# Encoder layer with mLSTM, latent attention and gated feed-forward for two sequences

A Trainium2 kernel in Tile, and a series of changes to it. Each change is traced through the code, then its result is given.

The kernel runs one encoder layer for two sequences of 512 tokens: a two-directional mLSTM branch, a latent attention branch with eight heads, a gated merge and a feed-forward part. Most products are formed from float32r high and low halves, and some of the wide projections use a seven-product block scheme. The attention loop goes over 16 units `u`, with four query blocks each: `score` fills a PSUM bank, `expo` writes a `p` tile, `turn` transposes it, and `weigh` multiplies by the values one pass later. Units below `EVEN` are normalised after `weigh` through `sums_row`; units 14 and 15 scale their `p` tiles in `even` before `turn`. While `pinned[0]` is true, V, S, E and GP each keep the order of the code, and Tile adds the waits between engines and for slots.

## The inputs

The reference program's inputs, by name, type and shape:

~~~text
x_prompt: float32 [1, 512, 1024]
x_sample: float32 [1, 512, 1024]
p_prompt: float32 [1, 1, 512, 256]
p_sample: float32 [1, 1, 512, 256]
g_mix: float32 [1, 1024]
w_in: float32 [1, 1024, 5712]
b_gate: float32 [1, 16]
conv_w: float32 [1, 5, 1024]
g_mhead: float32 [1, 1024]
w_mo: float32 [1, 1024, 1024]
g_q: float32 [1, 256]
w_uq: float32 [1, 256, 1536]
g_kv: float32 [1, 256]
w_ukv: float32 [1, 256, 2048]
w_ao: float32 [1, 1024, 1024]
w_out: float32 [1, 1024, 1024]
g_ffn: float32 [1, 1024]
w_gate: float32 [1, 1024, 2816]
w_up: float32 [1, 1024, 2816]
w_down: float32 [1, 2816, 1024]
w_ple: float32 [1, 256, 1024]
w_ple_gate: float32 [1, 1024, 1024]
g_final: float32 [1024]
~~~

## The kernel

This version passes the check below. Parts that the changes do not touch are left out, as marked.

~~~python
from contextlib import ExitStack
import concourse.bass as bass
import concourse.tile as tile
from concourse import mybir
from concourse._compat import with_exitstack
F32 = mybir.dt.float32
F32R = mybir.dt.float32r
I32 = mybir.dt.int32
AF = mybir.ActivationFunctionType
ALU = mybir.AluOpType
PSUM = bass.MemoryType.PSUM
DRAM = bass.MemoryType.DRAM
P = 128
T = 512
NB = T // P
G = 2
D = 1024
KD = D // P
MH = 4
AH = 8
FF = 2816
NF = FF // P
EPS = 1e-6
NEG = -1.0e30
MAGIC = 0x5F3759DF
FF_PARTS = [8, 8, 6]
COLS = dict(
# ... lines 28 to 30 left out
NCOL = 80
# ... lines 32 to 51 left out
FWD_OFF = [0, 4, 7, 9]
BWD_OFF = [0, 1, 3, 6]
@with_exitstack
def encoder_kernel(ctx: ExitStack, tc: tile.TileContext, a):
# ... lines 56 to 58 left out
        def __init__(self, e):
            self.e = e
        def __getattr__(self, name):
            f = getattr(self.e, name)
            if not pinned[0]:
                return f
            def call(*args, **kw):
                r = f(*args, **kw)
                tc.keep_in_program_order(r)
                return r
            return call
    V, S, E, GP = (Engine(e) for e in (nc.vector, nc.scalar, nc.tensor, nc.gpsimd))
    cp = ctx.enter_context(tc.tile_pool(name="const", bufs=1))
    sm = ctx.enter_context(tc.tile_pool(name="sm", bufs=1))
    dr = ctx.enter_context(tc.tile_pool(name="dr", bufs=1, space=DRAM))
    ids = [0]
    def nm(s):
        ids[0] += 1
        return f"{s}_{ids[0]}"
    class Slots:
        def __init__(self, name, side=None, **bufs):
            self.ctx = ExitStack()
            self.pool = self.ctx.enter_context(tc.tile_pool(name=name, bufs=1, side=side, reuse_waits="tile"))
            self.bufs = bufs
        def __call__(self, tag, n, dt=F32, shape=(P, T)):
            return self.pool.tile(list(shape), dt, name=nm(n), tag=tag, bufs=self.bufs[tag])
        def close(self):
            self.ctx.close()
    WP = Slots("WP", wst=2, whi=2, wlo=2)
    EV = Slots("EV", ch=2, bk=2)
    class Banks:
        def __init__(self, name, bufs, tags):
            self.ctx = ExitStack()
            self.pool = self.ctx.enter_context(tc.tile_pool(name=name, bufs=1, space=PSUM, reuse_waits="tile"))
            self.bufs = bufs
            self.tags = {n: t for t, ns in tags.items() for n in ns.split()}
        def __call__(self, n):
            t = self.tags[n]
            return self.pool.tile([P, T], F32, name=nm(n), tag=t, bufs=self.bufs[t])
    pb = [None]
    def banks(name, bufs, **tags):
        if pb[0]:
            pb[0].ctx.close()
        pb[0] = Banks(name, bufs, tags) if name else None
    def bank(n="mm"):
        return pb[0](n)
    banks("P1", dict(mm=3, sc=2, tp=2, bc=1), mm="mm", sc="sT nm", tp="ssc tpc vtp ht", bc="rbc")
    cols = cp.tile([P, NCOL], F32, name="cols")
    nc.sync.dma_start(cols, a["cols"])
    ident = cp.tile([P, P], F32, name="ident")
    def col(name, i=0):
        o = COLS[name][0] + i
        return cols[:, o : o + 1]
    one = cp.tile([P, 1], F32, name="one")
    GP.memset(one, 1.0)
    onesr = cp.tile([P, P], F32R, name="onesr")
    GP.tensor_copy(out=onesr, in_=one.to_broadcast([P, P]))
    ones = onesr.bitcast(F32)
    first = cp.tile([P, 1], F32, name="first")
    S.activation(out=first, in_=one, func=AF.Copy, scale=one)
    rcol = [cp.tile([P, 2 * NB], F32, name=f"rcol{g}") for g in range(G)]
    hg = cp.tile([P, 8], F32, name="hg")
    V.tensor_scalar(out=hg, in0=cols[:, 24:32], scalar1=0.5, scalar2=None, op0=ALU.mult)
    def lo_of(out, src, hi, e=V):
        e.tensor_tensor(out=out, in0=src, in1=hi.bitcast(F32), op=ALU.subtract)
    def split(src, sl, tag, n, e=V):
        hi = sl(tag, n + "h", F32R)
        S.copy(hi, src)
        lo = sl(tag, n + "l", F32R)
        lo_of(lo, src, hi, e)
        return hi, lo
# ... lines 130 to 151 left out
    def w8(name):
        return weight(a["w8"][W8[name]])
    def rsqrt(src, n, scale):
        w = 8 if n <= 8 else 32
        def tl(k, dt=F32, bufs=2):
            return sm.tile([P, w], dt, name=nm(k), tag=f"{k}{w}", bufs=1 if w != 8 or k in ("ri", "ru", "rv") else bufs)[:, :n]
# ... lines 158 to 177 left out
    def sumsq(pc, sqs, b0=0, nb=NB):
        for i in range(nb):
            for k, q in enumerate(sqs):
                E.matmul(
                    pc[:, 2 * i : 2 * i + 2], q[:, (b0 + i) * P : (b0 + i + 1) * P], ones[:, 0:2],
                    start=k == 0, stop=k == len(sqs) - 1,
                )
    def spread(r, diag, b0=0, nb=NB):
        rh = sm.tile([P, 8], F32R, name=nm("rh"), tag="rh", bufs=2)[:, 0 : 2 * nb]
        V.tensor_copy(out=rh, in_=r)
        rl = sm.tile([P, 8], F32, name=nm("rl"), tag="rl", bufs=2)[:, 0 : 2 * nb]
# ... lines 189 to 200 left out
    def spread_f32(r, b0=0, nb=NB, bn="rbc"):
        bc = bank(bn)
        for i in range(nb):
            E.matmul(
                bc[:, (b0 + i) * P : (b0 + i + 1) * P], r[:, 2 * i : 2 * i + 1].to_broadcast([P, P]), ident,
                start=True, stop=True,
            )
        return bc[:, b0 * P : (b0 + nb) * P]
    def rstd_bank(sqs, n, sl, keep=None, b0=0, nb=NB):
        pc = bank("ssc")
        sumsq(pc, sqs, b0, nb)
        r = rsqrt(pc[:, 0 : 2 * nb], 2 * nb, 1.0 / n)
        if keep is not None:
            V.tensor_copy(out=keep, in_=r)
        return spread(r, lambda: sl("tr", "diag", F32R), b0, nb)
    class SumSq:
        def __init__(self, sl, tag):
            self.sl, self.tag, self.sq = sl, tag, []
        def add(self, src, keep=False, tok=slice(0, T)):
            q = self.sl(self.tag, "sq")
            S.activation(out=q[:, tok], in_=src[:, tok], func=AF.Square)
            if self.sq and not keep:
                V.tensor_tensor(out=self.sq[0][:, tok], in0=self.sq[0][:, tok], in1=q[:, tok], op=ALU.add)
            else:
                self.sq.append(q)
        def rstd_bank(self, n, b0=0, nb=NB):
            return rstd_bank(self.sq, n, self.sl, None, b0, nb)
    def gsplit(src, gcol, sl, tag, n):
        hi = sl(tag, n + "h", F32R)
        S.activation(out=hi, in_=src, func=AF.Copy, scale=gcol)
        lo = sl(tag, n + "l", F32R)
        V.scalar_tensor_tensor(out=lo, in0=src, scalar=gcol, in1=hi.bitcast(F32), op0=ALU.mult, op1=ALU.subtract)
        return hi, lo
    LAT = Slots("LAT", "right", raw=8)
    H = Slots("H", h=32, rs=2)
    MC = Slots("MC", b1=2)
    X0 = Slots("X0", x=16, raw=2, tr=15)
    R = Slots("R", "right", r=12, tr=2)
# ... lines 239 to 249 left out
    def raw(bk, sl=LAT):
        t = sl("raw", "raw")
        S.copy(t, bk)
        return t
    def split_k(g, k):
        h[g].append(gsplit(xs[g][k], col("g_mix", k), H, "h", "h"))
# ... lines 256 to 273 left out
    def split_half(i, n):
        (hi, lo), c, st_ = parts[i], half[n], (wst, wq)[i]
        S.copy(hi[:, c], st_[:, c])
        lo_of(lo[:, c], st_[:, c], hi[:, c])
# ... lines 278 to 322 left out
    def hproj(w, g, out, bk=None):
        V.tensor_tensor(out=out, in0=rs1[g], in1=proj1(w, h[g]) if bk is None else bk, op=ALU.mult)
        return out
    gsd = [dr.tile([64, T], F32, name=f"gsd{g}") for g in range(G)]
    rid = [dr.tile([16, T], F32, name=f"rid{i}") for i in range(2)]
    lfd = dr.tile([16, T], F32, name="lfd")
# ... lines 329 to 342 left out
    nmd = dr.tile([64, T], F32, name="nmd")
    mcols = [MC.pool.tile([P, 5, NB, 2, 4], F32, name=f"mcols{g}") for g in range(G)]
    aug = MC.pool.tile([P, 2, NB, 2], F32, name="aug")
# ... lines 346 to 348 left out
    for d in range(2):
        m = MC.pool.tile([P, P], F32, name=f"mask{d}")
        nc.sync.dma_start(m, a["mask"][d])
        masks.append(m)
    def row(n):
        return R("r", n)[0:64]
    def dense(n):
        return R.pool.tile([P, 64], F32, name=n)
# ... lines 357 to 377 left out
    def flip(dst, src):
        V.tensor_copy(out=dst[0:32], in_=src[0:32])
        V.tensor_copy(out=dst[32:64], in_=src[32:64, ::-1])
# ... lines 381 to 389 left out
    A = [row(f"A{d}") for d in range(NB)]
    V.tensor_tensor(out=A[0], in0=ri, in1=b, op=ALU.subtract)
    M = row("M")
    mprev = sm.tile([64, 4], F32, name="mprev")
# ... lines 394 to 433 left out
    hzd = [[dr.tile([P, T], F32, name=f"hzd{g}_{c}") for c in range(8)] for g in range(G)]
    mst = [None] * MH
    def mlstm_proj(hd):
# ... lines 437 to 481 left out
        for g in range(G):
            (qh, ql), (kh, kl) = qk[g]
            st = []
            for j in range(NB):
# ... lines 486 to 490 left out
                s = M1("S", "st")
                S.activation(out=s, in_=bk, func=AF.Copy, scale=0.25 * P**-0.5)
                st.append(s)
            sts.append(st)
        to = [[None] * 2 for _ in range(G)]
        for c in range(2):
            w = w8(f"o{2 * hd + c}")
            for g in range(G):
                to[g][c] = hproj(w, g, M1("to", "to"))
                S.activation(out=to[g][c], in_=to[g][c], func=AF.Tanh, scale=0.5)
                hc = hg[:, 2 * hd + c : 2 * hd + c + 1]
                S.activation(out=to[g][c], in_=to[g][c], func=AF.Identity, scale=hc, bias=hc)
        mst[hd] = (sts, va, to)
    def mlstm_chain(hd, g):
# ... lines 505 to 507 left out
        ssq = sm.tile([P, NB], F32, name=nm("ssm"), tag="ssm", bufs=2)
        dn = sm.tile([P, 2 * NB], F32, name=nm("dn"), tag="dn", bufs=2)
        rc = sm.tile([P, 2 * NB], F32, name=nm("rc"), tag="rc", bufs=2)
        for d in range(2):
            rw = 32 * d + 4 * g + hd
            b0 = EV("bk", "b0")
            nc.sync.dma_start(b0, nmd[rw : rw + 1].to_broadcast([P, T]))
            b1 = MC("b1", "b1")
            GP.tensor_tensor(
                out=b1.rearrange("p (a b) -> p a b", a=NB), in0=b0.rearrange("p (a b) -> p a b", a=NB),
                in1=masks[d][:, None, :].to_broadcast([P, NB, P]), op=ALU.add,
            )
            w = M2("w", "w", F32, (P, 10 * P))
            phi = M2("ph", "ph", F32R, (P, 10 * P))
            plo = M2("pl", "pl", F32R, (P, 10 * P))
            offs = FWD_OFF if d == 0 else BWD_OFF
            for j in range(NB):
                blocks = range(j, NB) if d == 0 else range(0, j + 1)
                for n, i in enumerate(blocks):
                    src = b1 if i == j else b0
                    S.activation(
                        out=w[:, (offs[j] + n) * P : (offs[j] + n + 1) * P],
                        in_=src[:, i * P : (i + 1) * P],
                        func=AF.Exp,
                        bias=mcols[g][:, abs(i - j), j, d, hd : hd + 1],
                    )
# ... lines 534 to 538 left out
            for i in range(NB):
                js = list(range(0, i + 1)) if d == 0 else list(range(i, NB))
                bk = bank("nm")[:, 0:258]
                terms = []
                for j in js:
# ... lines 544 to 550 left out
                e = NB * d + i
                S.activation(out=dn[:, e : e + 1], in_=bk[:, 256:257], func=AF.Abs)
                V.tensor_scalar(
                    out=dn[:, e : e + 1], in0=dn[:, e : e + 1], scalar1=mcols[g][:, 4, i, d, hd : hd + 1],
                    scalar2=None, op0=ALU.max,
                )
                V.reciprocal(out=rc[:, e : e + 1], in_=dn[:, e : e + 1])
                if d == 0:
                    S.activation(out=hm[:, i, :], in_=bk[:, 0:256], func=AF.Copy, scale=rc[:, e : e + 1])
                else:
                    V.scalar_tensor_tensor(
                        out=hm[:, i, :], in0=bk[:, 0:256], scalar=rc[:, e : e + 1], in1=hm[:, i, :],
                        op0=ALU.mult, op1=ALU.add,
                    )
                    S.activation(out=bk[:, 0:256], in_=hm[:, i, :], func=AF.Square, accum_out=ssq[:, i : i + 1])
        rs = rsqrt(ssq, NB, 1.0 / 256)
        for i in range(NB):
# ... lines 568 to 575 left out
    def lat_norms():
        pairs = [(n, gn, g) for n, gn in (("ckv", "g_kv"), ("cq", "g_q")) for g in range(G)]
        pc = bank("ssc")
        for j, (n, gn, g) in enumerate(pairs):
            sq = [M1("tr", "sq") for _ in range(2)]
            for i in range(2):
                S.activation(out=sq[i], in_=early[f"{n}{i}", g], func=AF.Square)
            GP.tensor_tensor(out=sq[0], in0=sq[0], in1=sq[1], op=ALU.add)
            sumsq(pc[:, 8 * j : 8 * j + 8], sq[:1])
        ro = sm.tile([P, 32], F32, name="ro")
# ... lines 586 to 590 left out
        for j, (n, gn, g) in enumerate(pairs):
            c = slice(8 * j, 8 * j + 8)
            V.scalar_tensor_tensor(
                out=r[:, c], in0=r[:, c], scalar=SCALE if n == "cq" else 1.0, in1=rcol[g], op0=ALU.mult, op1=ALU.mult
            )
            bc = spread(r[:, c], lambda: M1("tr", "diag", F32R))
# ... lines 597 to 601 left out
        for g in range(G):
            if (hd, g) == LATN:
                lat_norms()
            mlstm_chain(hd, g)
        if hd < MH - 1:
            mlstm_proj(hd + 1)
    tmd = [[dr.tile([P, T], F32, name=f"tmd{g}_{c}") for c in range(KD)] for g in range(G)]
    tad = [[dr.tile([P, T], F32, name=f"tad{g}_{c}") for c in range(KD)] for g in range(G)]
    def merge_gate(name, dst, c):
        w = w8(f"{name}{c}")
        for g in range(G):
            t = hproj(w, g, EV("bk", "tg"))
            S.activation(out=t, in_=t, func=AF.Tanh, scale=0.5)
            nc.sync.dma_start(dst[g][c], t)
    bulk = [(n, d, c) for c in range(KD) for n, d in (("gm", tmd), ("ga", tad))]
    for _ in range(BULK[0]):
        merge_gate(*bulk.pop(0))
    M2.close()
    M1.close()
    MC.close()
    banks("P2", dict(pj=2, sc=3, tp=2, av=1), pj="mm pj", sc="sc", tp="pt", av="av")
    Q = Slots("Q", vt=2, rb=1, qkv=12, qst=4, p=3, ph=1, pl=1)
    QL = Slots("QL", lat=16)
    lat = {}
    for n in ("cq", "ckv"):
        lat[n] = [[split(early[f"{n}{i}", g], QL, "lat", n) for i in range(2)] for g in range(G)]
    LAT.close()
    AX = Slots("AX", "right", rt=4)
    vd = [[dr.tile([NB, P, T], F32, name=f"vd{g}{i}") for i in range(2)] for g in range(G)]
    def v_proj(half):
        st = WP("wst", "wst", F32, (P, 1024))
        nc.sync.dma_start(st, a["wv"][half])
        w = [split(st[:, k * T : (k + 1) * T], H, "h", "wv") for k in range(2)]
        for g in range(G):
            for i in range(NB):
                bk = bank(("mm", "sc")[i % 2])
                for k in range(2):
                    whi, wlo = w[k]
                    hi, lo = (x[:, i * P : (i + 1) * P] for x in lat["ckv"][g][k])
                    E.matmul(bk, hi, whi, start=k == 0, stop=False)
                    E.matmul(bk, lo, whi, start=False, stop=False)
                    E.matmul(bk, hi, wlo, start=False, stop=k == 1)
                t = H("h", "vst")
                S.copy(t, bk)
                nc.sync.dma_start(vd[g][half][i], t)
    ozd = [[dr.tile([P, T], F32, name=f"ozd{g}_{c}") for c in range(AH)] for g in range(G)]
    rsd = [[dr.tile([NB, P], F32, name=f"rsd{g}_{c}") for c in range(AH)] for g in range(G)]
    cos = Q.pool.tile([P, T], F32, name="cos")
    nc.sync.dma_start(cos, a["cos"])
    sin = Q.pool.tile([P, T], F32, name="sin")
    nc.sync.dma_start(sin, a["sin"])
    def rope_steps(t, s):
        for i in range(2):
            f, o = slice(64 * i, 64 * i + 64), slice(64 - 64 * i, 128 - 64 * i)
            yield V.tensor_tensor(out=s[o], in0=t[f], in1=sin[f], op=ALU.mult)
        yield V.tensor_tensor(out=t, in0=t, in1=cos, op=ALU.mult)
        yield V.tensor_tensor(out=t, in0=t, in1=s, op=ALU.add)
    kst = []
    for g in range(G):
# ... lines 661 to 665 left out
        kh = Q.pool.tile([P, T], F32R, name=f"kh{g}")
        kl = Q.pool.tile([P, T], F32R, name=f"kl{g}")
# ... lines 668 to 671 left out
    NU = len(halves_)
    was, wload, qn, kn, vn, vts, rots, rsteps, qst, att = ({} for _ in range(10))
    def wa_load(hd):
        wload[hd] = WP("wst", "wst", F32, (P, 1024))
        nc.sync.dma_start(wload[hd][:, 0:768], a["wa"][hd])
    QK, RO = slice(256, 768), slice(0, 256)
    def wa_hi(hd, c):
        if hd not in was:
            was[hd] = [WP(n, n, F32R, (P, 1024)) for n in ("whi", "wlo")]
        S.copy(was[hd][0][:, c], wload[hd][:, c])
    def wa_lo(hd, c):
        hi, lo = was[hd]
        lo_of(lo[:, c], wload[hd][:, c], hi[:, c])
    def wa_split(hd, c):
        wa_hi(hd, c)
        wa_lo(hd, c)
    def rot_proj(m, g):
        t, w = AX("rt", "rp"), AX("rt", "rs")
        S.copy(t, proj1(was[max(2 * m - 1, 0)], lat["cq"][g], 2, 0, "pj"))
        rots[m, g] = (t, w)
        rsteps[m, g] = rope_steps(t, w)
    def rot(m, g, n):
        for _ in range(n):
            next(rsteps[m, g])
    def rot_hi(m, g):
        t, w = rots[m, g]
        S.copy(w.bitcast(F32R), t)
    def rot_lo(m, g):
        t, w = rots[m, g]
        V.tensor_tensor(out=t.bitcast(F32R), in0=t, in1=w, op=ALU.subtract)
    def rot_put(m, g):
        t, w = rots[m, g]
        qst[m, g] = [Q("qst", "qs", F32R) for _ in range(2)]
        for i, st in enumerate(qst[m, g]):
            for b in range(4):
                f = 32 * i + 64 * (b // 2)
                nc.sync.dma_start(st.bitcast(F32)[32 * b : 32 * b + 32], (w, t)[b % 2][f : f + 32])
    def proj_hi(to, u, n, off):
        hd, g = halves_[u]
        bk = proj1(was[hd], lat[n][g], 2, off, "pj")
        hi = Q("qkv", "qh", F32R)
        S.copy(hi, bk)
        to[u] = (hi, Q("qkv", "ql", F32R), bk)
    def proj_lo(to, u):
        hi, lo, bk = to[u]
        lo_of(lo, bk, hi)
    def v_load(u):
        hd, g = halves_[u]
        vt = vts[u] = Q("vt", "avt")
        c = hd % 4 * P
        nc.sync.dma_start(vt.rearrange("p (a b) -> p a b", a=NB), vd[g][hd // 4].rearrange("a p c -> p a c")[:, :, c : c + P])
    def v_split(u):
        vn[u] = [Q("qkv", n, F32R) for n in ("vh", "vl")]
        S.copy(vn[u][0], vts[u])
        lo_of(vn[u][1], vts[u], vn[u][0], V if u == NU - 1 else GP)
    def score(u, i):
        hd, g = halves_[u]
        if i == 0:
            att[u] = dict(
                mx=sm.tile([P, NB], F32, name=nm("mx"), tag="mx", bufs=2),
                den=sm.tile([P, NB], F32, name=nm("den"), tag="den", bufs=2),
                rc=sm.tile([P, NB], F32, name=nm("rc4"), tag="rc4", bufs=1),
                bk={}, p={}, tp={},
            )
        x, c, q2 = att[u], slice(i * P, (i + 1) * P), qst[hd // 2, g][hd % 2]
        bk = x["bk"][i] = bank("sc")
        E.matmul(bk, qn[u][0][:, c], kn[u][0], start=True, stop=False)
        E.matmul(bk, qn[u][0][:, c], kn[u][1], start=False, stop=False)
        E.matmul(bk, q2[:, c], kst[g][0], start=False, stop=False)
        E.matmul(bk, q2[:, c], kst[g][1], start=False, stop=False)
        E.matmul(bk, qn[u][1][:, c], kn[u][0], start=False, stop=True)
        V.tensor_reduce(out=x["mx"][:, i : i + 1], in_=bk, axis=mybir.AxisListType.X, op=ALU.max, negate=True)
    def expo(u, i):
        x = att[u]
        p = x["p"][i] = Q("p", "p")
        S.activation(
            out=p, in_=x["bk"][i], func=AF.Exp, bias=x["mx"][:, i : i + 1], accum_out=x["den"][:, i : i + 1]
        )
    def even(u, i):
        x = att[u]
        V.reciprocal(out=x["rc"][:, i : i + 1], in_=x["den"][:, i : i + 1])
        V.tensor_scalar(out=x["p"][i], in0=x["p"][i], scalar1=x["rc"][:, i : i + 1], scalar2=None, op0=ALU.mult)
    def turn(u, i):
        x = att[u]
        if i == 0:
            x["ph"] = Q("ph", "aph", F32R, (P, NB, T))
            x["pl"] = Q("pl", "apl", F32R, (P, NB, T))
        tp = bank("pt")
        for j in range(NB):
            E.transpose(tp[:, j * P : (j + 1) * P], x["p"][i][:, j * P : (j + 1) * P], ident)
        x["tp"][i] = tp.rearrange("p (a b) -> p a b", a=NB)
        S.copy(x["ph"][:, :, i * P : (i + 1) * P], x["tp"][i])
    def turn_lo(u, i):
        x, c = att[u], slice(i * P, (i + 1) * P)
        lo_of(x["pl"][:, :, c], x["tp"][i], x["ph"][:, :, c])
    def sums_row(u):
        hd, g = halves_[u]
        x = att[u]
        tp = bank("pt")
        E.transpose(tp[0:NB, 0:P], x["rc"], ident)
        rb = x["rb"] = Q("rb", "rb")
        S.copy(rb[0:NB, 0:P], tp[0:NB, 0:P])
        GP.dma_start(rsd[g][hd], rb[0:NB, 0:P])
        GP.dma_start(rb, rsd[g][hd].rearrange("a p -> (a p)")[None, :].to_broadcast([P, T]))
    def weigh(u):
        x, (vh, vl) = att[u], vn[u]
        ob = x["ob"] = bank("av")
        for j in range(NB):
            c = slice(j * P, (j + 1) * P)
            E.matmul(ob, vh[:, c], x["ph"][:, j], start=j == 0, stop=False)
            E.matmul(ob, vl[:, c], x["ph"][:, j], start=False, stop=False)
        for j in range(NB):
            E.matmul(ob, vh[:, j * P : (j + 1) * P], x["pl"][:, j], start=False, stop=j == NB - 1)
    def weighed(u):
        hd, g = halves_[u]
        x = att[u]
        o = EV("ch", "oz")
        if u >= EVEN:
            S.copy(o, x["ob"])
        else:
            V.tensor_tensor(out=o, in0=x["ob"], in1=x["rb"], op=ALU.mult)
        GP.dma_start(ozd[g][hd], o)
    def load(src, sl=EV, tag="bk", n="ld"):
        t = sl(tag, n)
        nc.sync.dma_start(t, src)
        return t
    late = {}
    NAMES = ("P1", "P2", "P7", "P6", "P5", "Q4", "P3")
    def op(name, n, dt):
        return (H if name in ("P1", "P2", "P7", "P6") else late["OP"])("h", n, dt)
    class Ops:
        def __init__(self, raw, tmp, sums):
            self.raw, self.tmp, self.sums = raw, tmp, sums
            self.r, self.t, self.x = {}, {}, {}
        def get(self, n, k):
            if (n, k) not in self.r:
                self.r[n, k] = self.raw({"a": 0, "b": 1, "c": 0, "d": 1}[n], k + 4 * (n in "cd"))
            return self.r[n, k]
        def part(self, name, k):
            if name in ("P1", "P2", "P3"):
                return self.get({"P1": "a", "P2": "c", "P3": "d"}[name], k)
            add = self.sums(name).tensor_tensor
            if name == "P7":
                t = self.t[k] = self.tmp() or self.get("b", k)
                add(out=t, in0=self.get("b", k), in1=self.get("d", k), op=ALU.subtract)
            elif name == "P6":
                t = self.t[k]
                add(out=t, in0=t, in1=self.get("a", k), op=ALU.subtract)
            elif name == "P5":
                t = self.get("a", k)
                add(out=t, in0=t, in1=self.get("b", k), op=ALU.subtract)
            elif k in self.t:
                t = self.t[k]
                add(out=t, in0=t, in1=self.get("c", k), op=ALU.add)
            else:
                t = self.get("c", k)
                add(out=t, in0=t, in1=self.get("a", k), op=ALU.subtract)
                add(out=t, in0=t, in1=self.get("d", k), op=ALU.subtract)
            return t
# ... lines 831 to 841 left out
    def wpair():
        sl, tag = ((WP, "whi"), (WP, "wlo"), (WX, "wp"), (WP, "whi"), (WP, "wlo"))[wpn[0] % 5]
        wpn[0] += 1
        return sl(tag, "wp", F32R, (P, 1024))
    def wsplit(src):
        n, t = src.shape[-1], wpair()
        hi, lo = t[:, 0:n], t[:, n : 2 * n]
        S.copy(hi, src)
        lo_of(lo, src, hi)
        return hi, lo
    class Seven:
        def __init__(self, srcs, kh, ops, out, adds=None):
            n = kh * P
            self.adds = adds or GP
            st = []
            for sl, src in zip((WP, WX) if wsn[0] % 4 < 2 else (WX, WP), srcs):
# ... lines 858 to 863 left out
        def weights(self, name):
            n, (a11, a12, a21, a22) = self.n, self.st
            if name == "P1":
                src = a11
            elif name == "P2":
                src = a12
            elif name == "P7":
                src = WX("s3", "s3")[:, :n]
                self.adds.tensor_tensor(out=src, in0=a11, in1=a21, op=ALU.add)
                self.adds.tensor_tensor(out=a21, in0=a21, in1=a22, op=ALU.add)
            elif name == "P6":
                self.adds.tensor_tensor(out=a11, in0=a11, in1=a21, op=ALU.add)
                src = a11
            elif name == "P5":
                src = a21
            elif name == "Q4":
                src = a22
            else:
# ... lines 882 to 884 left out
        def product(self, name):
            if name == "P6" and "P7" not in self.w:
                self.w["P7"] = self.weights("P7")
            if name not in self.w:
                self.w[name] = self.weights(name)
            whi, wlo = self.w[name]
            b, first = {"P1": ("b1", 1), "P6": ("b1", 0), "P5": ("b1", 0), "P3": ("b1", 0), "P2": ("b0", 1),
                        "P7": ("b2", 1), "Q4": ("b2", 0)}[name]
            if first:
                self.bk[b] = bank(b)
            bk = self.bk[b]
            sk = dict(skip_group_check=True)
            for k in range(self.kh):
                c = slice(k * P, (k + 1) * P)
                hi, lo = self.ops.x[name][k]
                E.matmul(bk, whi[:, c], hi, start=bool(first) and k == 0, stop=False, **sk)
                E.matmul(bk, whi[:, c], lo, start=False, stop=False, **sk)
                E.matmul(bk, wlo[:, c], hi, start=False, stop=k == self.kh - 1, **sk)
            self.out(name, self.bk)
    def chain(quads, head=False, look=4):
# ... lines 905 to 913 left out
        for i in range(1 if head else 0, len(quads)):
            for n in ends.get(i, full):
                if n[0] != "+":
                    order.append((i, n))
                elif i + 1 < len(quads):
                    order.append((i + 1, n[1:]))
        made = {}
        def make(i):
            if i not in made:
                made[i] = quads[i][1]()
        for at, (q, n) in enumerate(order):
# ... lines 925 to 929 left out
    def outputs(put):
        keep = {}
        def out(name, bk):
            if name in ("P1", "P6", "P5"):
                t = late["OP"]("ev", "u")
                S.copy(t, bk["b1"])
                keep[name] = t
            if name in ("P2", "P5", "Q4"):
                t = keep[{"P2": "P1", "P5": "P5", "Q4": "P6"}[name]]
                b = bk["b0" if name == "P2" else "b2"]
                V.tensor_tensor(out=t, in0=b, in1=t, op=ALU.add if name == "P2" else ALU.subtract)
                put({"P2": (0, 0), "P5": (1, 1), "Q4": (1, 0)}[name], t)
            if name == "P3":
                put((0, 1), bk["b1"])
        return out
    evn = [0]
    def ev4(n):
        evn[0] += 1
        return EV(("ch", "bk")[evn[0] % 2], n)
    def load4(src):
        t = ev4("ld")
        nc.sync.dma_start(t, src)
        return t
    stage = [(H, "rs"), (H, "rs"), (EV, "bk"), (EV, "bk")]
    raws = [0]
    def hraw(g, k):
        raws[0] += 1
        return load(hzd[g][k], *stage[raws[0] % 4])
    hops = Ops(hraw, None, lambda n: V)
    hops.tmp = lambda: None
    z1d = [[dr.tile([P, T], F32, name=f"z1d{g}_{c}") for c in range(KD)] for g in range(G)]
    def put_z(c):
        def put(at, t):
            cc, g = c + 4 * at[0], at[1]
            m = load4(tmd[g][cc])
            V.scalar_tensor_tensor(out=m, in0=m, scalar=1.0, in1=t, op0=ALU.add, op1=ALU.mult)
            nc.sync.dma_start(z1d[g][cc], m)
        return put
    def pair(kind, c, ops, put):
        e = V if (kind, c) in (("mo", 0), ("mo", 3), ("ao", 0)) else GP
        srcs = [a["w8"][W8[f"{kind}{i}"]] for i in (c, c + 4)]
        return ops, lambda: Seven(srcs, 4, ops, outputs(put), e)
    wa_load(0)
    wa_split(0, RO)
    wa_split(0, QK)
    for g in range(G):
        rot_proj(0, g)
    for to, n, off in ((kn, "ckv", 512), (qn, "cq", 256)):
        proj_hi(to, 0, n, off)
        proj_lo(to, 0)
    for g in range(G):
        rot(0, g, 4)
        rot_hi(0, g)
        rot_lo(0, g)
        rot_put(0, g)
    for _ in range(BULK[1]):
        merge_gate(*bulk.pop(0))
    was.clear()
    v_proj(0)
    wa_load(0)
    wa_split(0, QK)
    v_proj(1)
    wa_load(1)
    hlo = {}
    def hop_load(k):
        for x in "acbd":
            hops.get(x, k)
    def hop_hi(n, src):
        hi, lo = op(n, "xh", F32R), op(n, "xl", F32R)
        S.copy(hi, src)
        hops.x.setdefault(n, []).append((hi, lo))
        hlo[n] = (lo, src, hi)
    def hop_lo(n):
        lo_of(*hlo[n])
    hop_load(0)
    v_load(0)
    pinned[0] = True
    for u in range(NU + 1):
        now, then, nxt, last = u < NU, u > 0, u + 1 < NU, u == NU - 1
        m, r = u // 4, u % 4
        more = m < 3
        todo_ = {}
        def fill(slot):
            for f, *args in todo_.get(slot, ()):
                f(*args)
        if now and r == 0:
            p7 = [None]
            def p7_sum():
                p7[0] = hops.part("P7", m)
            todo_ = {
# ... lines 1020 to 1022 left out
                "e": [(hop_lo, "P2")],
                "late": [(lambda: hop_hi("P7", p7[0]),)],
                "f": [(hop_lo, "P7")],
            }
            if more:
                todo_["mid"].insert(0, (wa_hi, 2 * m + 1, RO))
                todo_["d"].insert(0, (wa_lo, 2 * m + 1, RO))
                todo_["end"] = [(rot_proj, m + 1, 0)]
                if m == 0:
                    todo_["late"].append((wa_hi, 1, QK))
                    todo_["f"].append((wa_lo, 1, QK))
        if more and r == 1:
            todo_ = {
                "a": [(rot, m + 1, 0, 1)],
                "b": [(rot, m + 1, 0, 1)],
                "c": [(rot, m + 1, 0, 1)],
                "d": [(rot, m + 1, 0, 1)],
                "late": [(rot_hi, m + 1, 0), (wa_hi, 2 * m + 2, QK)],
                "f": [(wa_lo, 2 * m + 2, QK)],
                "end": [(rot_proj, m + 1, 1)],
            }
        if more and r == 2:
            todo_ = {
                "a": [(rot_lo, m + 1, 0)],
                "b": [(rot, m + 1, 1, 1)],
                "c": [(rot, m + 1, 1, 1)],
                "d": [(rot, m + 1, 1, 2)],
                "late": [(rot_hi, m + 1, 1)],
                "end": [(rot_put, m + 1, 0)],
            }
        if now and r == 3:
            p6 = [None]
            def p6_sum():
                p6[0] = hops.part("P6", m)
            def p6_lo():
                hop_lo("P6")
                if m < 3:
                    hop_load(m + 1)
            todo_ = {"a": [(p6_sum,)], "mid": [(lambda: hop_hi("P6", p6[0]),)], "d": [(p6_lo,)]}
            if more:
                todo_["b"] = [(rot_lo, m + 1, 1)]
                todo_["late"] = [(wa_hi, 2 * m + 3, QK)]
                todo_["f"] = [(wa_lo, 2 * m + 3, QK)]
                todo_["end"] = [(rot_put, m + 1, 1)]
        def odd(v, i):
            if EVEN <= v < NU:
                even(v, i)
        if now:
            score(u, 0)
        if then:
            odd(u - 1, 3)
        fill("a")
        if now:
            expo(u, 0)
            score(u, 1)
        if nxt and more and r in (0, 2):
            wa_load(2 * m + 2 + r // 2)
        fill("b")
        if then:
            turn(u - 1, 3)
        if now:
            expo(u, 1)
        if then:
            if u - 1 < EVEN:
                V.reciprocal(out=att[u - 1]["rc"], in_=att[u - 1]["den"])
            turn_lo(u - 1, 3)
        odd(u, 0)
        fill("c")
        if nxt:
            proj_hi(kn, u + 1, "ckv", 512)
            proj_lo(kn, u + 1)
        if nxt:
            v_load(u + 1)
        if then and u - 1 < EVEN:
            sums_row(u - 1)
        odd(u, 1)
        fill("mid")
        fill("d")
        if last:
            score(u, 2)
        if then:
            weigh(u - 1)
        if now:
            v_split(u)
            turn(u, 0)
            if last:
                expo(u, 2)
            turn_lo(u, 0)
            score(u, 3 if last else 2)
            turn(u, 1)
            expo(u, 3 if last else 2)
            turn_lo(u, 1)
        if last:
            weighed(u - 1)
        odd(u, 2)
        fill("e")
        if nxt:
            proj_hi(qn, u + 1, "cq", 256)
        fill("late")
        if now and not last:
            score(u, 3)
        if nxt:
            proj_lo(qn, u + 1)
        if now:
            turn(u, 2)
            if not last:
                expo(u, 3)
            turn_lo(u, 2)
        if then and not last:
            weighed(u - 1)
        fill("f")
        fill("end")
        if u == 12:
            AX.close()
            WX = Slots("WX", "right", wst=2, s3=2, wp=1)
        if u == NU - 2:
            QL.close()
            X2 = Slots("X2", "right", x=16)
    pinned[0] = False
    hops.r, hops.t, hops.sums = {}, {}, lambda n: GP
    hops.raw = lambda g, k: load(hzd[g][k], X2, "x")
    Q.close()
    late["OP"] = Slots("OP", h=24, sg=4, ev=8)
    yr = [[None] * KD for _ in range(G)]
    banks("PF", dict(b0=2, b1=3, b2=2, sp=1), b0="b0", b1="b1", b2="b2", sp="sp")
    def put_y(c):
        def put(at, t):
            cc, g = c + 4 * at[0], at[1]
            z = load4(z1d[g][cc])
            y = load(tad[g][cc], late["OP"] if c == 0 else X2, "sg" if c == 0 else "x")
            V.scalar_tensor_tensor(out=y, in0=y, scalar=1.0, in1=t, op0=ALU.add, op1=ALU.mult)
            V.tensor_tensor(out=y, in0=y, in1=z, op=ALU.add)
            yr[g][cc] = y
        return put
    oops = Ops(lambda g, k: load(ozd[g][k], X2, "x"), lambda: late["OP"]("ev", "t"), lambda n: V)
    chain(
        [pair("mo", c, hops, put_z(c)) for c in range(4)] + [pair("ao", c, oops, put_y(c)) for c in range(4)],
    )
    y = [[None] * KD for _ in range(G)]
    for g in range(G):
        for k in (0, 4, 1, 5, 2, 6, 3, 7):
            t = yr[g][k]
            hi = H("h", "yh", F32R)
            S.activation(out=hi, in_=t, func=AF.Copy, scale=0.5)
            lo = H("h", "yl", F32R)
            V.scalar_tensor_tensor(out=lo, in0=t, scalar=0.5, in1=hi.bitcast(F32), op0=ALU.mult, op1=ALU.subtract)
            y[g][k] = (hi, lo)
    OP = late["OP"]
    banks("P3", dict(mm=5, tp=1, bc=2), mm="mm", tp="ssc", bc="rbc")
    class Sl:
        def __call__(self, tag, n, dt=F32, shape=(P, T)):
            return OP("ev" if tag in ("ch", "tr") else "h", n, dt, shape)
# ... lines 1175 to 1178 left out
    def sums(g, b0=0, nb=NB):
        pc[g] = bank("ssc")
        sumsq(pc[g], ss[g].sq, b0, nb)
    def inv(g, nb=NB):
        r2[g] = rsqrt(pc[g][:, 0 : 2 * nb], 2 * nb, 1.0 / D)
    def hn(g, k):
        t = OP("h", "hn")
        V.scalar_tensor_tensor(out=t, in0=x2[g][k], scalar=col("g_ffn", k), in1=rs2[g], op0=ALU.mult, op1=ALU.mult)
        return t
    h2 = Ops(hn, lambda: OP("ev", "t"), lambda n: V)
    def spread2(g):
        rs2[g] = spread_f32(r2[g])
    def out_proj(g, c, w, mid=None):
        bk = proj1(w, y[g], mid=mid)
        x = load(a[f"x{g}"][c], X2, "x", "x2")
        V.tensor_tensor(out=x, in0=x, in1=bk, op=ALU.add)
        x2[g][c] = x
        ss[g].add(x)
# ... lines 1197 to 1200 left out
    for c in range(KD):
        nxt = w8(f"out{c + 1}") if c < KD - 1 else None
        pinned[0] = c == KD - 1
        out_proj(1, c, w, {0: lambda: sums(0), 1: lambda: spread2(0)}.get(c))
        w = nxt
        if c == 0:
            inv(0)
# ... lines 1208 to 1210 left out
        if c == 3:
            pp = [[split(load(a[f"p{g}"][k], OP, "ev"), OP, "h", "pl") for k in range(2)] for g in range(G)]
        if c == 5:
            st = [load(a["wple"][i // 2][:, i % 2 * T : i % 2 * T + T], OP, "ev") for i in range(4)]
            wpn[0] = 2
            wple.append(wsplit(st[0]))
    emd = [[dr.tile([P, T], F32, name=f"emd{g}_{c}") for c in range(KD)] for g in range(G)]
    todo = [(c, g) for c in range(KD) for g in range(G)]
    emn = [0]
    def em_tile():
        sl_, tag = ((OP, "sg"), (EV, "ch"), (OP, "sg"), (EV, "bk"))[emn[0] % 4]
        emn[0] += 1
        return sl_(tag, "em")
# ... lines 1224 to 1239 left out
    for k in range(4):
        h2.get("b", k)
        h2.get("d", k)
        emb((3, 3, 2, 2)[k])
    assert not todo
    pinned[0] = False
    for n in ("P7", "P6", "P3", "P5", "Q4"):
        h2.need(n)
    banks("PF", dict(b0=2, b1=3, b2=2, sp=1), b0="b0", b1="b1", b2="b2", sp="sp")
    actd = {}
    sgn = [0]
    def sg_tile():
        sl_, tag = ((H, "rs"), (OP, "sg"), (EV, "ch"), (OP, "sg"), (EV, "bk"))[sgn[0] % 5]
        sgn[0] += 1
        return sl_(tag, "sg")
    def gate_up(f1, f2):
        sg, ac = {}, {}
        g_ = V if f2 == NF - 1 else GP
        def gate(at, t):
            sg[at] = sg_tile()
            S.activation(out=sg[at], in_=t, func=AF.Silu)
        def up(at, t):
            e = V if at == (0, 1) else g_
            e.tensor_tensor(out=sg[at], in0=sg[at], in1=t, op=ALU.mult)
            ac[at] = sg[at]
            if len(ac) == 4:
# ... lines 1266 to 1271 left out
                for n, t_ in zip(NAMES, (a_, c_, t3, t2, t1, t4, d_)):
                    actd[f1, n] = dr.tile([P, T], F32, name=nm("actd"))
                    (GP if f2 == NF - 1 else nc.sync).dma_start(actd[f1, n], t_)
        def make(kind, put):
            e = V if f1 == 0 or f2 == NF - 1 else GP
            return h2, lambda: Seven([a["w8"][W8[f"{kind}{f}"]] for f in (f1, f2)], 4, h2, outputs(put), e)
        return [make("fg", gate), make("fu", up)]
    class Loaded:
        def __init__(self, f0, nk):
            self.f0, self.nk, self.x = f0, nk, {}
        def need(self, name):
            if name not in self.x:
                self.x[name] = []
                for j in range(self.nk):
# ... lines 1286 to 1292 left out
        def put(to, b, op=ALU.add):
            V.tensor_tensor(out=to, in0=to, in1=b, op=op)
# ... lines 1295 to 1336 left out
    def halves(c):
        st = (WP, WX)[c % 2]("wst", "wst", F32, (P, 1024))
        nc.sync.dma_start(st, a["w8"][W8[f"pg{c}"]])
        return [wsplit(st[:, j * T : (j + 1) * T]) for j in range(2)]
# ... lines 1341 to 1352 left out
    def embed(c, g, bk, tok=slice(0, T), bp=None, keep=False):
        bp = load(emd[g][c], OP, "h") if bp is None else bp
        t, x = sl("h", "pt")[:, tok], x2[g][c][:, tok]
        S.activation(out=t, in_=bk, func=AF.Tanh, scale=0.5)
        V.scalar_tensor_tensor(out=t, in0=t, scalar=1.0, in1=bp[:, tok], op0=ALU.add, op1=ALU.mult)
        V.scalar_tensor_tensor(out=x, in0=t, scalar=0.5, in1=x, op0=ALU.mult, op1=ALU.add)
        ss[g].add(x2[g][c], keep, tok)
# ... lines 1360 to 1383 left out
    def last_out(g, cs, xg, b0, nb):
        n, k = nb * P, len(cs)
        tok = slice(b0 * P, b0 * P + n)
        x3_ = xg.rearrange("p (c t) -> p c t", c=k)
        V.tensor_tensor(out=x3_, in0=x3_, in1=rs2[g][:, None, :].to_broadcast([P, k, n]), op=ALU.mult)
        nc.sync.dma_start(a[f"out{g}"][cs[0] : cs[0] + k][:, :, tok].rearrange("c p t -> p c t"), x3_)
    def spread3(g, b0=0, nb=NB):
        rs2[g] = spread_f32(r2[g], b0, nb)
# ... lines 1392 to 1450 left out
LEAD = 2
SCALE = (128 + 64) ** -0.5
WARM = 9
LATN = (3, 0)
BULK = [10, 6]
EVEN = 14
# ... lines 1457 to 1460 left out
    def chunked(w):
        k, n = w.shape
        return np.ascontiguousarray(w.reshape(k // P, P, n // P, P).transpose(2, 1, 0, 3)).reshape(n // P, P, k)
    def tr(x):
        return np.ascontiguousarray(x.T).reshape(-1, P, T)
# ... lines 1466 to 1500 left out
    def put(name, v):
        o, n = COLS[name]
        cols[:, o : o + n] = v
# ... lines 1504 to 1522 left out
def kernel(**inputs):
# ... lines 1524 to 1528 left out
    a = {k: nc.dram_tensor(k, v.shape, F32, kind="ExternalInput").ap() for k, v in arrays.items()}
    for g in range(G):
        a[f"out{g}"] = nc.dram_tensor(f"out{g}", (KD, P, T), F32, kind="ExternalOutput").ap()
# ... lines 1532 to 1536 left out
~~~

## The check

Each version is built for the chip and then run in the instruction-level simulator with its race detector on. The run must end, and the outputs must be finite and agree with the reference within bounds. A version can fail by a data race (a PSUM bank conflict among them), a semaphore race, a deadlock, NaN or inf, wrong values, a read of memory that it has not written, or a refusal by the build. The simulator fills memory that was never written with NaN and refuses most reads of bytes that still belong to an earlier tile. Tile gives a tile its slot at its first write; tiles of one tag take their slots in the order in which the code first writes them, while other ready work may be reordered; a deadlock over slots is found when the kernel is built.

## Change 1, to the kernel above

~~~diff
--- before.py
+++ after.py
@@ -750,7 +750,7 @@
     def even(u, i):
         x = att[u]
         V.reciprocal(out=x["rc"][:, i : i + 1], in_=x["den"][:, i : i + 1])
-        V.tensor_scalar(out=x["p"][i], in0=x["p"][i], scalar1=x["rc"][:, i : i + 1], scalar2=None, op0=ALU.mult)
+        S.activation(out=x["p"][i], in_=x["p"][i], func=AF.Copy, scale=x["rc"][:, i : i + 1])
     def turn(u, i):
         x = att[u]
         if i == 0:
@@ -990,7 +990,7 @@
     wa_split(0, QK)
     v_proj(1)
     wa_load(1)
-    hlo = {}
+    hlo, evened = {}, set()
     def hop_load(k):
         for x in "acbd":
             hops.get(x, k)
~~~

The change moves the in-place multiply of p in even from V.tensor_scalar to S.activation with func=AF.Copy and scale set to the unit's rc column, and creates an unused set evened. Two things are to be checked: whether the pinned order of S lets each even wait for V.reciprocal without a cycle, and whether turn transposes every p tile only after its scaling.

In pass 14 V runs `V.reciprocal(out=att[u - 1]["rc"], in_=att[u - 1]["den"])` for unit 13 and then the reciprocal inside `odd(u, 0)`. `rc4` has one slot, so the second one waits for the transpose in `sums_row(13)`, and the scaling on S waits for V. S then stands ahead of its copy in `proj_hi(kn, u + 1, "ckv", 512)`.

E needs neither. That projection takes one of two `pj` banks, both read out in pass 13. The transpose takes the `pt` bank that `turn_lo(u, 2)` read in pass 13, and its input `rc` is already written. E reaches it alone, frees the slot, and V and S follow. The wait has an end. In pass 15 the first reciprocal of unit 15 waits for the scaling in `odd(u - 1, 3)`, whose inputs V and S wrote before it.

Each `p` tile is scaled in place and then read by `turn`. `odd(u, 0)` and `odd(u, 1)` stand above `turn(u, 0)`, `odd(u, 2)` above `turn(u, 2)`, and `odd(u - 1, 3)` above `turn(u - 1, 3)`. Tile orders each read by E after the write by S. All eight tiles of units 14 and 15 are scaled once, and `evened` is never read.

Verdict: it passes the check.

Result: the version passed the check.

## Change 2, on top of change 1

~~~diff
--- before.py
+++ after.py
@@ -730,7 +730,7 @@
             att[u] = dict(
                 mx=sm.tile([P, NB], F32, name=nm("mx"), tag="mx", bufs=2),
                 den=sm.tile([P, NB], F32, name=nm("den"), tag="den", bufs=2),
-                rc=sm.tile([P, NB], F32, name=nm("rc4"), tag="rc4", bufs=1),
+                rc=sm.tile([P, NB], F32, name=nm("rc4"), tag="rc4", bufs=2),
                 bk={}, p={}, tp={},
             )
         x, c, q2 = att[u], slice(i * P, (i + 1) * P), qst[hd // 2, g][hd % 2]
@@ -1050,7 +1050,7 @@
                 "late": [(rot_hi, m + 1, 1)],
                 "end": [(rot_put, m + 1, 0)],
             }
-        if now and r == 3:
+        if (more and r == 3) or (m == 3 and r == 1):
             p6 = [None]
             def p6_sum():
                 p6[0] = hops.part("P6", m)
@@ -1065,7 +1065,8 @@
                 todo_["f"] = [(wa_lo, 2 * m + 3, QK)]
                 todo_["end"] = [(rot_put, m + 1, 1)]
         def odd(v, i):
-            if EVEN <= v < NU:
+            if EVEN <= v < NU and (v, i) not in evened:
+                evened.add((v, i))
                 even(v, i)
         if now:
             score(u, 0)
@@ -1086,12 +1087,10 @@
             if u - 1 < EVEN:
                 V.reciprocal(out=att[u - 1]["rc"], in_=att[u - 1]["den"])
             turn_lo(u - 1, 3)
-        odd(u, 0)
         fill("c")
         if nxt:
             proj_hi(kn, u + 1, "ckv", 512)
             proj_lo(kn, u + 1)
-        if nxt:
             v_load(u + 1)
         if then and u - 1 < EVEN:
             sums_row(u - 1)
@@ -1102,36 +1101,41 @@
             score(u, 2)
         if then:
             weigh(u - 1)
-        if now:
+        if last:
+            expo(u, 2)
+            weighed(u - 1)
+            v_split(u)
+            score(u, 3)
+            odd(u, 2)
+            for i in range(NB - 1):
+                turn(u, i)
+                if i == 0:
+                    expo(u, 3)
+                    odd(u, 3)
+                turn_lo(u, i)
+        elif now:
             v_split(u)
             turn(u, 0)
-            if last:
-                expo(u, 2)
             turn_lo(u, 0)
-            score(u, 3 if last else 2)
+            score(u, 2)
             turn(u, 1)
-            expo(u, 3 if last else 2)
+            expo(u, 2)
             turn_lo(u, 1)
-        if last:
+            odd(u, 2)
+            fill("e")
+            proj_hi(qn, u + 1, "cq", 256)
+            fill("late")
+            score(u, 3)
+            proj_lo(qn, u + 1)
+            turn(u, 2)
+            expo(u, 3)
+            turn_lo(u, 2)
+            if then:
+                weighed(u - 1)
+            fill("f")
+            fill("end")
+        else:
             weighed(u - 1)
-        odd(u, 2)
-        fill("e")
-        if nxt:
-            proj_hi(qn, u + 1, "cq", 256)
-        fill("late")
-        if now and not last:
-            score(u, 3)
-        if nxt:
-            proj_lo(qn, u + 1)
-        if now:
-            turn(u, 2)
-            if not last:
-                expo(u, 3)
-            turn_lo(u, 2)
-        if then and not last:
-            weighed(u - 1)
-        fill("f")
-        fill("end")
         if u == 12:
             AX.close()
             WX = Slots("WX", "right", wst=2, s3=2, wp=1)
@@ -1144,7 +1148,7 @@
     Q.close()
     late["OP"] = Slots("OP", h=24, sg=4, ev=8)
     yr = [[None] * KD for _ in range(G)]
-    banks("PF", dict(b0=2, b1=3, b2=2, sp=1), b0="b0", b1="b1", b2="b2", sp="sp")
+    banks("PF", dict(b1=3, b0=2, b2=2, sp=1), b0="b0", b1="b1", b2="b2", sp="sp")
     def put_y(c):
         def put(at, t):
             cc, g = c + 4 * at[0], at[1]
~~~

The change gives rc4 two slots, guards odd with evened, moves the last P6 work to m == 3, r == 1, drops one odd call, and rearranges the last pass and the PF dictionary. Two things are to be checked: whether expo(u, 3) in the last pass finds a free p slot, and whether even scales every p tile of units from EVEN on exactly once before turn reads it.

`p` has three slots. In pass 15 `turn(u - 1, 3)` reads the last tile of unit 14, and `expo` for blocks 0, 1 and 2 fills the three slots. In the new loop `turn(u, 0)` stands before `expo(u, 3)` and is the last reader of block 0. E gets there because the `sc` bank for `score(u, 3)` was read by `expo(u, 0)`. The fourth tile finds its slot.

The deleted `odd(u, 0)` was the only call with block 0. What remains is `odd(u, 1)`, `odd(u, 2)`, `odd(u - 1, 3)` and, in the last pass, `odd(u, 3)`. `evened` therefore collects six of the eight pairs; (14, 0) and (15, 0) are missing.

`turn(u, 0)` transposes raw exponentials for query tokens 0 to 127 of both units. Nothing divides them later: `sums_row` runs only for `u - 1 < EVEN`, and `weighed` does `S.copy(o, x["ob"])` for `u >= EVEN`. Each of those rows is too large by its own `den`, a sum of 512 terms whose largest is 1. The numbers stay finite and flow through `ozd` to the outputs as wrong values.

Verdict: it gives wrong values.

Result: the version gave wrong values.

~~~text
output 0 (1, 512, 1024): relative error 1.557e-02 (under 2e-2 is asked for); farthest at (0, 73, 614): -0.4233696162700653 for -1.2490533590316772
output 1 (1, 512, 1024): relative error 2.287e-02 (under 2e-2 is asked for); farthest at (0, 104, 847): -1.2754364013671875 for -0.5025544762611389
~~~

## Change 3, to the kernel above

~~~diff
--- before.py
+++ after.py
@@ -620,7 +620,7 @@
     M1.close()
     MC.close()
     banks("P2", dict(pj=2, sc=3, tp=2, av=1), pj="mm pj", sc="sc", tp="pt", av="av")
-    Q = Slots("Q", vt=2, rb=1, qkv=12, qst=4, p=3, ph=1, pl=1)
+    Q = Slots("Q", vt=1, rb=1, qkv=12, qst=4, p=4, ph=1, pl=1)
     QL = Slots("QL", lat=16)
     lat = {}
     for n in ("cq", "ckv"):
~~~

The change gives the pool Q one vt slot instead of two and four p slots instead of three, and leaves the order of the code as it is. Two things are to be checked: whether v_split(u) can read and release the only vt slot without waiting on v_load(u + 1), and whether the p tiles take and release four slots in the order in which expo writes them.

`v_load(u + 1)` stands above `v_split(u)`, and its DMA writes the only `vt` slot, so it waits for the two readers in `v_split(u)`. Those are `S.copy(vn[u][0], vts[u])` and `lo_of` on GP, or on V for the last unit. They need the data of `v_load(u)`, issued a pass earlier. The load goes through `nc.sync`, which is not one of the pinned wrappers V, S, E and GP, so a waiting load blocks none of them. The sync work between the two lines is `hop_load(m + 1)`, whose tiles serve the next value of `m`. `v_split(u)` needs nothing behind the waiting load, and the wait runs one way.

`expo` writes the `p` tiles in the order 0 to 3. With four slots, `expo(u + 1, i)` takes the place of block `i` of unit `u`, whose last reader is `turn(u, i)`. Blocks 0 to 2 are turned in pass `u`, and block 3 early in pass `u + 1`, above the `expo` that needs it. In size nothing moves: the five tags `vt`, `rb`, `qkv`, `qst` and `p` held 22 tiles of 2048 bytes and still do.

Verdict: it passes the check.

Result: the version passed the check.

## Change 4, on top of change 1

~~~diff
--- before.py
+++ after.py
@@ -620,7 +620,7 @@
     M1.close()
     MC.close()
     banks("P2", dict(pj=2, sc=3, tp=2, av=1), pj="mm pj", sc="sc", tp="pt", av="av")
-    Q = Slots("Q", vt=2, rb=1, qkv=12, qst=4, p=3, ph=1, pl=1)
+    Q = Slots("Q", vt=1, rb=1, qkv=12, qst=4, p=4, ph=1, pl=1)
     QL = Slots("QL", lat=16)
     lat = {}
     for n in ("cq", "ckv"):
@@ -730,7 +730,7 @@
             att[u] = dict(
                 mx=sm.tile([P, NB], F32, name=nm("mx"), tag="mx", bufs=2),
                 den=sm.tile([P, NB], F32, name=nm("den"), tag="den", bufs=2),
-                rc=sm.tile([P, NB], F32, name=nm("rc4"), tag="rc4", bufs=1),
+                rc=sm.tile([P, NB], F32, name=nm("rc4"), tag="rc4", bufs=2),
                 bk={}, p={}, tp={},
             )
         x, c, q2 = att[u], slice(i * P, (i + 1) * P), qst[hd // 2, g][hd % 2]
@@ -1050,7 +1050,7 @@
                 "late": [(rot_hi, m + 1, 1)],
                 "end": [(rot_put, m + 1, 0)],
             }
-        if now and r == 3:
+        if (more and r == 3) or (m == 3 and r == 1):
             p6 = [None]
             def p6_sum():
                 p6[0] = hops.part("P6", m)
@@ -1065,8 +1065,29 @@
                 todo_["f"] = [(wa_lo, 2 * m + 3, QK)]
                 todo_["end"] = [(rot_put, m + 1, 1)]
         def odd(v, i):
-            if EVEN <= v < NU:
+            if EVEN <= v < NU and (v, i) not in evened:
+                evened.add((v, i))
                 even(v, i)
+        if last:
+            for i in range(NB - 1):
+                score(u, i)
+                if i == 0:
+                    odd(u - 1, 3)
+                expo(u, i)
+                odd(u, i)
+                if i == 1:
+                    turn(u - 1, 3)
+                    turn_lo(u - 1, 3)
+                    v_split(u)
+            score(u, 3)
+            expo(u, 3)
+            odd(u, 3)
+            weigh(u - 1)
+            weighed(u - 1)
+            for i in range(NB - 1):
+                turn(u, i)
+                turn_lo(u, i)
+            continue
         if now:
             score(u, 0)
         if then:
@@ -1080,58 +1101,48 @@
         fill("b")
         if then:
             turn(u - 1, 3)
+        odd(u, 0)
         if now:
             expo(u, 1)
         if then:
             if u - 1 < EVEN:
                 V.reciprocal(out=att[u - 1]["rc"], in_=att[u - 1]["den"])
             turn_lo(u - 1, 3)
-        odd(u, 0)
         fill("c")
         if nxt:
             proj_hi(kn, u + 1, "ckv", 512)
             proj_lo(kn, u + 1)
-        if nxt:
-            v_load(u + 1)
         if then and u - 1 < EVEN:
             sums_row(u - 1)
         odd(u, 1)
         fill("mid")
         fill("d")
-        if last:
-            score(u, 2)
         if then:
             weigh(u - 1)
         if now:
             v_split(u)
+            v_load(u + 1)
             turn(u, 0)
-            if last:
-                expo(u, 2)
             turn_lo(u, 0)
-            score(u, 3 if last else 2)
+            score(u, 2)
             turn(u, 1)
-            expo(u, 3 if last else 2)
+            expo(u, 2)
             turn_lo(u, 1)
-        if last:
+            odd(u, 2)
+            fill("e")
+            proj_hi(qn, u + 1, "cq", 256)
+            fill("late")
+            score(u, 3)
+            proj_lo(qn, u + 1)
+            turn(u, 2)
+            expo(u, 3)
+            turn_lo(u, 2)
+            if then:
+                weighed(u - 1)
+            fill("f")
+            fill("end")
+        else:
             weighed(u - 1)
-        odd(u, 2)
-        fill("e")
-        if nxt:
-            proj_hi(qn, u + 1, "cq", 256)
-        fill("late")
-        if now and not last:
-            score(u, 3)
-        if nxt:
-            proj_lo(qn, u + 1)
-        if now:
-            turn(u, 2)
-            if not last:
-                expo(u, 3)
-            turn_lo(u, 2)
-        if then and not last:
-            weighed(u - 1)
-        fill("f")
-        fill("end")
         if u == 12:
             AX.close()
             WX = Slots("WX", "right", wst=2, s3=2, wp=1)
@@ -1144,7 +1155,7 @@
     Q.close()
     late["OP"] = Slots("OP", h=24, sg=4, ev=8)
     yr = [[None] * KD for _ in range(G)]
-    banks("PF", dict(b0=2, b1=3, b2=2, sp=1), b0="b0", b1="b1", b2="b2", sp="sp")
+    banks("PF", dict(b1=3, b0=2, b2=2, sp=1), b0="b0", b1="b1", b2="b2", sp="sp")
     def put_y(c):
         def put(at, t):
             cc, g = c + 4 * at[0], at[1]
~~~

The change sets vt=1, p=4 and two rc4 slots, moves v_load after v_split, runs odd(u, 0) before expo(u, 1), moves the last P6 work earlier, and gives the last unit its own branch. Two things are to be checked: whether two rc4 slots suffice for the order in which units 13 to 15 first write rc, and whether four p slots suffice until turn(u, 0) in that branch.

In pass 14 `odd(u, 0)` now stands above unit 13's `V.reciprocal(out=att[u - 1]["rc"], in_=att[u - 1]["den"])`, so first writes run 12, 14, 13, 15. Units 11 and 12 were read by `sums_row` in passes 12 and 13, which leaves both slots free. Unit 14 takes one and holds it until `odd(u - 1, 3)` in pass 15. Unit 13 takes the other, and `sums_row(13)` releases it in pass 14. Unit 15 first writes in pass 15, when that slot is free. Two slots carry the whole order.

In the branch for the last unit one `p` tile of unit 14, block 3, is still live. `expo` for blocks 0 and 1 makes three. `turn(u - 1, 3)` at `i == 1` then reads the old tile for the last time, block 2 brings the count to three again, and `expo(u, 3)` makes four. Four slots hold all blocks of unit 15 until `turn(u, 0)`. Every block passes `odd` before its `turn`, and block 3 is turned in pass 16, where `evened` stops a second scaling.

Verdict: it passes the check.

Result: the version passed the check.

## Change 5, to the kernel above

~~~diff
--- before.py
+++ after.py
@@ -1080,6 +1080,7 @@
         fill("b")
         if then:
             turn(u - 1, 3)
+        odd(u, 0)
         if now:
             expo(u, 1)
         if then:
~~~

The change adds a call odd(u, 0) between turn(u - 1, 3) and expo(u, 1), and keeps the later odd(u, 0) call. Two things are to be checked: whether the single rc4 slot serves att[u - 1]["rc"] and att[u]["rc"] in the order in which the code first writes them, and whether each p tile is multiplied by its reciprocal exactly once before turn reads it.

Unit 14 is the first for which `odd` acts. In pass 14 the added call puts its reciprocal, the first write of unit 14's `rc`, above `V.reciprocal(out=att[u - 1]["rc"], in_=att[u - 1]["den"])`, the first write of unit 13's. The tag `rc4` has `bufs=1`. Unit 12's tile was read by `sums_row` in pass 13, so the slot is free and unit 14 takes it; none are left.

Unit 13's reciprocal now waits for unit 14's tile. That tile is used up to `even(14, 3)`, called as `odd(u - 1, 3)` in pass 15. `pinned[0]` keeps V in code order, so this call stands behind unit 13's reciprocal. The circle is closed: the reciprocal waits for the slot, the slot for `odd(14, 3)`, and that for the reciprocal. The build finds this deadlock.

A second fault lies at the `p` tiles. `odd` has no guard here, so block 0 of units 14 and 15 is multiplied by its reciprocal twice before `turn(u, 0)`. That would show only in values, and the build stops earlier.

Verdict: it deadlocks.

Result: the version deadlocked.

~~~text
DeadlockException: Deadlock detected!
Tile wst_1562_8735 (needed by I-8736, InstDMACopy from kernel.py::859) is waiting for a slot of tag 'wst' of pool 'WP' (bufs=2); all of that tag's slots are held by wst_1490_8437, wst_1533_8575.
Tile wst_1561_8733 (needed by I-8734, InstDMACopy from kernel.py::859) is waiting for a slot of tag 'wst' of pool 'WX' (bufs=2); all of that tag's slots are held by wst_1491_8439, wst_1534_8577.
Tile wp_1554_8674 (needed by I-8675, InstTensorCopy from kernel.py::849) is waiting for a slot of tag 'wp' of pool 'WX' (bufs=1); all of that tag's slots are held by wp_1515_8519.
Tile ld_1553_8670 (needed by I-8671, InstDMACopy from kernel.py::951) is waiting for a slot of tag 'bk' of pool 'EV' (bufs=2); all of that tag's slots are held by ld_1346_7821, ld_1513_8512.
[cut]
~~~

## Change 6, on top of change 4

~~~diff
--- before.py
+++ after.py
@@ -620,7 +620,7 @@
     M1.close()
     MC.close()
     banks("P2", dict(pj=2, sc=3, tp=2, av=1), pj="mm pj", sc="sc", tp="pt", av="av")
-    Q = Slots("Q", vt=1, rb=1, qkv=12, qst=4, p=4, ph=1, pl=1)
+    Q = Slots("Q", vt=2, rb=1, qkv=12, qst=4, p=3, ph=1, pl=1)
     QL = Slots("QL", lat=16)
     lat = {}
     for n in ("cq", "ckv"):
~~~

The change sets the pool Q back to two vt slots and three p slots, and keeps the separate branch for the last unit. Two things are to be checked: whether each vt tile holds its own unit's data until v_split has read it, and whether expo(u, 3) in the last branch can get one of the three p slots, given where turn(u, 0) stands.

`v_load(u + 1)` stands directly behind `v_split(u)`. With two `vt` slots the load writes the place of unit `u - 1`, whose two readers in `v_split(u - 1)` ran a pass before. Unit `u`'s own tile sits in the other slot. For unit 15 the load is issued in pass 14 and read by `v_split(u)` at `i == 1` of the last branch. Each tile keeps its data until it is split.

In that branch `turn(u - 1, 3)` frees unit 14's last `p` tile, and blocks 0, 1 and 2 of unit 15 then fill all three slots. `expo(u, 3)` stands above `turn(u, 0)`, so S must wait there for E to transpose block 0.

E can do so. Its order is `score(u, 3)`, `weigh(u - 1)`, `turn(u, 0)`. `weigh` needs `ph`, `pl` and `vn` of unit 14, written earlier, and the `av` bank read in pass 14. The transposes need block 0 as scaled by `odd(u, 0)`, which S ran before the wait, and the `pt` bank that `turn_lo(14, 2)` released. Nothing on this path stands behind `expo(u, 3)` on S, so the slot comes free.

Verdict: it passes the check.

Result: the version passed the check.

## Change 7, on top of change 4

~~~diff
--- before.py
+++ after.py
@@ -620,7 +620,7 @@
     M1.close()
     MC.close()
     banks("P2", dict(pj=2, sc=3, tp=2, av=1), pj="mm pj", sc="sc", tp="pt", av="av")
-    Q = Slots("Q", vt=1, rb=1, qkv=12, qst=4, p=4, ph=1, pl=1)
+    Q = Slots("Q", vt=2, rb=1, qkv=12, qst=4, p=3, ph=1, pl=1)
     QL = Slots("QL", lat=16)
     lat = {}
     for n in ("cq", "ckv"):
@@ -730,7 +730,7 @@
             att[u] = dict(
                 mx=sm.tile([P, NB], F32, name=nm("mx"), tag="mx", bufs=2),
                 den=sm.tile([P, NB], F32, name=nm("den"), tag="den", bufs=2),
-                rc=sm.tile([P, NB], F32, name=nm("rc4"), tag="rc4", bufs=2),
+                rc=sm.tile([P, NB], F32, name=nm("rc4"), tag="rc4", bufs=1),
                 bk={}, p={}, tp={},
             )
         x, c, q2 = att[u], slice(i * P, (i + 1) * P), qst[hd // 2, g][hd % 2]
@@ -1068,26 +1068,6 @@
             if EVEN <= v < NU and (v, i) not in evened:
                 evened.add((v, i))
                 even(v, i)
-        if last:
-            for i in range(NB - 1):
-                score(u, i)
-                if i == 0:
-                    odd(u - 1, 3)
-                expo(u, i)
-                odd(u, i)
-                if i == 1:
-                    turn(u - 1, 3)
-                    turn_lo(u - 1, 3)
-                    v_split(u)
-            score(u, 3)
-            expo(u, 3)
-            odd(u, 3)
-            weigh(u - 1)
-            weighed(u - 1)
-            for i in range(NB - 1):
-                turn(u, i)
-                turn_lo(u, i)
-            continue
         if now:
             score(u, 0)
         if then:
@@ -1112,16 +1092,30 @@
         if nxt:
             proj_hi(kn, u + 1, "ckv", 512)
             proj_lo(kn, u + 1)
+            v_load(u + 1)
         if then and u - 1 < EVEN:
             sums_row(u - 1)
         odd(u, 1)
         fill("mid")
         fill("d")
+        if last:
+            score(u, 2)
         if then:
             weigh(u - 1)
-        if now:
+        if last:
+            expo(u, 2)
+            weighed(u - 1)
             v_split(u)
-            v_load(u + 1)
+            score(u, 3)
+            odd(u, 2)
+            for i in range(NB - 1):
+                turn(u, i)
+                if i == 0:
+                    expo(u, 3)
+                    odd(u, 3)
+                turn_lo(u, i)
+        elif now:
+            v_split(u)
             turn(u, 0)
             turn_lo(u, 0)
             score(u, 2)
~~~

The change sets vt=2, p=3 and one rc4 slot, replaces the last unit's branch by cases in the common path, and moves v_load back behind proj_lo(kn, u + 1). Two things are to be checked: whether the one rc4 slot serves units 13 and 14 in the order in which the code first writes their rc, and whether expo(u, 3) in the last pass finds a free p slot.

The version it starts from has `odd(u, 0)` above `expo(u, 1)`, and that line stays. In pass 14 V therefore writes unit 14's `rc` first and reaches `V.reciprocal(out=att[u - 1]["rc"], in_=att[u - 1]["den"])` for unit 13 after it. `rc4` now has `bufs=1`. `sums_row(12)` released the slot in pass 13, unit 14 takes it, and unit 13's reciprocal finds none.

Unit 14's tile is released only after `even(14, 3)`, called as `odd(u - 1, 3)` in pass 15: a reciprocal on V, then a scaling on S. V is pinned, so that reciprocal cannot pass the one of unit 13. Unit 13 waits for the slot, the slot waits for `odd(14, 3)`, and `odd(14, 3)` waits behind unit 13 on V. Nothing in the circle can move, and the build reports a deadlock.

The `p` slots are not at fault. In the last pass blocks 0, 1 and 2 hold the three slots, and `turn(u, 0)` reads block 0 before `expo(u, 3)` asks for a place. That pass is never reached by V.

Verdict: it deadlocks.

Result: the version deadlocked.

~~~text
DeadlockException: Deadlock detected!
Tile wst_1562_8731 (needed by I-8732, InstDMACopy from kernel.py::859) is waiting for a slot of tag 'wst' of pool 'WP' (bufs=2); all of that tag's slots are held by wst_1490_8433, wst_1533_8571.
Tile wst_1561_8729 (needed by I-8730, InstDMACopy from kernel.py::859) is waiting for a slot of tag 'wst' of pool 'WX' (bufs=2); all of that tag's slots are held by wst_1491_8435, wst_1534_8573.
Tile wp_1554_8670 (needed by I-8671, InstTensorCopy from kernel.py::849) is waiting for a slot of tag 'wp' of pool 'WX' (bufs=1); all of that tag's slots are held by wp_1515_8515.
Tile wp_1537_8593 (needed by I-8594, InstTensorCopy from kernel.py::849) is waiting for a slot of tag 'wlo' of pool 'WP' (bufs=2); all of that tag's slots are held by wlo_1361_7878, wp_1511_8491.
[cut]
~~~
